# A change to a kernel

A Trainium2 kernel in Tile. Each change is traced through the code before it is run; then its result is given, and at the end why.

## The inputs

From the reference program:

~~~python
D_MODEL = 1024
BATCH = 1
SEQ = 256
DEPTH = 2
CTX_LEN = 256
GRID_W = 64
N_BRANCH = 3
BRANCH_W = 512
MLA_HEADS = 8
MLA_NOPE = 64
MLA_ROPE = 32
MLA_QK = MLA_NOPE + MLA_ROPE
MLA_V = BRANCH_W // MLA_HEADS
MLA_Q_LORA = 256
MLA_KV_LORA = 128
GLA_HEADS = 4
GLA_DK = (D_MODEL // 2) // GLA_HEADS
GLA_DV = BRANCH_W // GLA_HEADS
GLA_GATE_RANK = 16
GLA_GATE_NORMALIZER = 16.0
RET_HEADS = 4
RET_DK = BRANCH_W // RET_HEADS
RET_DV = BRANCH_W // RET_HEADS
D_FF = 2816
CONV_W = 3
CHUNK = 64
Q_BLOCK = 128
ROPE_THETA = 10000.0
RET_THETA = 10000.0
EPS = 1e-6
F32 = jnp.float32
N_IN = sum(width for _, width in IN_LAYOUT)
CTX_SIDE = ('mla_kv', 'mla_kr', 'gla_k', 'gla_v', 'gla_rf', 'gla_rb', 'ret_k', 'ret_v')
QUERY_SIDE = ('mla_q', 'gla_q', 'gla_g', 'ret_q', 'ret_g', 'gate_mla', 'gate_gla', 'gate_ret')
kernel_name = 'hybrid_mla_gla_retention_dit_block'
_drawn_inputs = setup_inputs
def setup_inputs(seed: int = 0) -> dict:
    key = jax.random.key(seed)
    ks = iter(jax.random.split(key, 32))
    def nrm(shape, scale):
        return scale * jax.random.normal(next(ks), shape, F32)
    def gain(shape):
        return 1.0 + nrm(shape, 0.02)
    L, D = DEPTH, D_MODEL
    ret_base = jnp.log(-jnp.log1p(-(2.0 ** (-5.0 - jnp.arange(RET_HEADS, dtype=F32)))))
    return {
        'x': nrm((BATCH, SEQ, D), 1.0),
        'c': nrm((BATCH, D), 1.0),
        'ctx': nrm((BATCH, CTX_LEN, D), 1.0),
        'c_ctx': nrm((D,), 1.0),
        'w_ada': nrm((L, D, 6 * D), 0.5 * D ** -0.5),
        'b_ada': nrm((L, 6 * D), 0.02),
        'norm1_w': gain((L, D)),
        'norm2_w': gain((L, D)),
        'w_in': nrm((L, D, N_IN), D ** -0.5),
        'b_gate': nrm((L, N_BRANCH, D), 0.02),
        'mla_q_norm_a': gain((L, MLA_Q_LORA)),
        'mla_w_qb': nrm((L, MLA_Q_LORA, MLA_HEADS * MLA_QK), MLA_Q_LORA ** -0.5),
        'mla_kv_norm_a': gain((L, MLA_KV_LORA)),
        'mla_w_kvb': nrm((L, MLA_KV_LORA, MLA_HEADS * (MLA_NOPE + MLA_V)), MLA_KV_LORA ** -0.5),
        'mla_q_norm': gain((L, MLA_QK)),
        'mla_k_norm': gain((L, MLA_QK)),
        'gla_w_gk2': nrm((L, 2, GLA_GATE_RANK, GLA_HEADS * GLA_DK), GLA_GATE_RANK ** -0.5),
        'gla_b_gk': nrm((L, 2, GLA_HEADS * GLA_DK), 0.1),
        'gla_o_norm': gain((L, GLA_DV)),
        'ret_decay': ret_base + nrm((L, 2, RET_HEADS), 0.01),
        'w_branch': nrm((L, N_BRANCH, BRANCH_W, D), BRANCH_W ** -0.5),
        'w_out': nrm((L, D, D), D ** -0.5),
        'w_ffn_in': nrm((L, D, 2 * D_FF), D ** -0.5),
        'w_dw': nrm((L, CONV_W, D_FF), CONV_W ** -0.5),
        'b_dw': nrm((L, D_FF), 0.02),
        'w_ffn_out': nrm((L, D_FF, D), D_FF ** -0.5),
    }
def setup_inputs(seed=0):
    import zlib
    import numpy as np
    out = dict(_drawn_inputs(seed))
    spreads = {}
    factors = {'norm1_w': 6.446,
     'norm2_w': 5.993,
     'b_gate': 8.0,
     'mla_q_norm_a': 8.0,
     'mla_kv_norm_a': 8.0,
     'mla_q_norm': 8.0,
     'mla_k_norm': 8.0,
     'gla_b_gk': 7.675,
     'gla_o_norm': 8.0,
     'b_dw': 8.0}
    for name, (base, spread) in spreads.items():
        noise = np.random.default_rng([zlib.crc32(name.encode()), seed]).standard_normal(out[name].shape)
        drawn = base * np.exp(spread * noise) if base else spread * noise
        out[name] = jnp.asarray(drawn.astype(out[name].dtype))
    for name, factor in factors.items():
        out[name] = (out[name] * factor).astype(out[name].dtype)
    return out
~~~

## The kernel

This version passes the check below. Parts that the changes do not touch are left out, as marked.

~~~python
import math
from contextlib import ExitStack, nullcontext
import numpy as np
import concourse.bass as bass
import concourse.tile as tile
from concourse import mybir
from concourse._compat import with_exitstack
F32 = mybir.dt.float32
F32R = mybir.dt.float32r
BF16 = mybir.dt.bfloat16
I32 = mybir.dt.int32
U8 = mybir.dt.uint8
AF = mybir.ActivationFunctionType
ALU = mybir.AluOpType
AX = mybir.AxisListType
D = 1024
KD = 8
L = 2
T = 512
NH_MLA, NOPE, ROPE, QK = 8, 64, 32, 96
NH = 4
DK = 128
CHUNK = 64
DFF = 2816
NFF = DFF // 128
FF_SPLIT = (0, 7, 14, 22)
EPS = 1e-6
ROPE_PERM = list(range(0, 8)) + list(range(16, 24)) + list(range(8, 16)) + list(range(24, 32))
C_MQ, C_MKV, C_MKR = 0, 256, 384
C_GQ, C_GK, C_GV, C_GG = 416, 928, 1440, 1952
C_RF = 2464
C_RQ, C_RK, C_RV, C_RG = 2496, 3008, 3520, 4032
C_GATE = 4544
P_N1, P_N2, P_BG, P_QNA, P_KVNA, P_BGK, P_ON = 0, 8, 16, 40, 42, 43, 51
P_WDW, P_BDW, P_QN, P_KN, P_RD, P_QNR, P_KNR = 52, 118, 140, 141, 142, 150, 182
P_BADA = 214
NPAR = 262
K_ID, K_R, K_COS, K_SIN, K_C32, K_S32 = 0, 128, 640, 1152, 1664, 1728
K_SEL = 1792
NCST = 1794
# ... lines 41 to 43 left out
    def inputs(k, q, vg, p):
        return ([("b", k, 2 * p + h) for h in range(2)] + [("b", q, 2 * p + h) for h in range(2)]
                + [("vg", vg, p, i) for i in range(4)])
# ... lines 47 to 56 left out
    if l:
        for f in range(NFF):
            u += [("ffg", f), ("ffu", f)] + ([("fot", f - 2)] if f > 1 else [])
        return u + [("fot", NFF - 2), ("fot", NFF - 1)]
    for a, b in zip(FF_SPLIT[:-1], FF_SPLIT[1:]):
        for f in range(a, b):
            u += [("ffg", f), ("ffu", f)] if f == 0 or f > a else [("ffu", f)]
        u += [("ffg", b)] if b < NFF else []
        u += [("fo", a, f) for f in range(8)]
    return u
FO = [(a, b - a) for a, b in zip(FF_SPLIT, FF_SPLIT[1:])]
def unit_cols(u):
    return 896 if u[0] == "mla" else 128 * dict(FO)[u[1]] if u[0] == "fo" else 1024
UNITS = list(dict.fromkeys(unit_order(0) + unit_order(1)))
UIDX = {u: i for i, u in enumerate(UNITS)}
NU = len(UNITS)
SEQ = [(l, u) for l in range(L) for u in unit_order(l)]
LATE = len(unit_order(0))
SPLIT_IN_U = {SEQ.index(x) for x in [(0, ("wo", 4)), (0, ("fo", FF_SPLIT[2], 4)), (0, ("ffg", 0))]}
@with_exitstack
def kernel_body(ctx, tc, wu, wad0, wadT, crow, hin, cond, cst, msk, par, wqb, wkvb, wgk2, out, dbg=None):
    nc = tc.nc
    PE, ACT, DVE, POOL = nc.tensor, nc.scalar, nc.vector, nc.gpsimd
    PS = bass.MemoryType.PSUM
    cpool = ctx.enter_context(tc.tile_pool(name="cpool", bufs=1))
    wp = ctx.enter_context(tc.tile_pool(name="wp", bufs=3))
    ap = ctx.enter_context(tc.tile_pool(name="ap", bufs=2))
    up = ctx.enter_context(tc.tile_pool(name="up", bufs=25))
    s1 = ctx.enter_context(tc.tile_pool(name="s1", bufs=8))
    t2 = ctx.enter_context(tc.tile_pool(name="t2", bufs=4))
    st = ctx.enter_context(tc.tile_pool(name="st", bufs=16))
    pm = ctx.enter_context(tc.tile_pool(name="pm", bufs=4, space=PS))
    pd = ctx.enter_context(tc.tile_pool(name="pd", bufs=4, space=PS))
    cnt = [0]
    def nm(s):
        cnt[0] += 1
        return f"{s}{cnt[0]}"
    def U(shape, dt=F32):
        return up.tile(shape, dt, tag="u", name=nm("u"))
    def TT(shape, dt=F32):
        return up.tile(shape, dt, tag="u", name=nm("t"))
    def T2(shape, dt=F32):
        return t2.tile(shape, dt, tag="t2", name=nm("s"))
    def T3(shape, dt=F32):
        return t2.tile(shape, dt, tag="t3", bufs=7, name=nm("y"))
    def S1(shape, dt=F32):
        return s1.tile(shape, dt, tag="s1", name=nm("x"))
    def ST(n, dt=F32):
        return st.tile([128, n], dt, tag="st", name=nm("st"))
    def PM(shape=(128, 512)):
        return pm.tile(list(shape), F32, tag="m", name=nm("pm"))
    def PD(shape=(128, 512)):
        return pd.tile(list(shape), F32, tag="d", name=nm("pd"))
    cs = cpool.tile([128, NCST], F32, name="cs")
    craw = ST(16)
# ... lines 112 to 114 left out
    def load_h(s):
        hs = [U([128, 4, 256]) for _ in range(2)]
        for b in range(2):
            nc.sync.dma_start(out=hs[b], in_=hin[s, b])
        return hs
    h = {s: load_h(s) for s in (1, 0)}
    pr = [cpool.tile([128, NPAR], F32, name=f"pr{l}") for l in range(L)]
    nc.sync.dma_start(out=pr[0], in_=par[0])
    mk = cpool.tile([128, 2, 128], U8, name="mk")
    onh, bgh = [], []
    def load_rest():
# ... lines 126 to 128 left out
        DVE.tensor_copy(out=mk, in_=mkf)
        nc.sync.dma_start(out=cs[:, K_R:K_C32], in_=cst[:, K_R:K_C32])
        nc.sync.dma_start(out=pr[1], in_=par[1])
        for l in range(L):
            o = cpool.tile([128, 1], F32, name=f"onh{l}")
            POOL.tensor_scalar(out=o, in0=pr[l][:, P_ON:P_ON + 1], scalar1=0.5, scalar2=None, op0=ALU.mult)
            onh.append(o)
        for l in range(L):
            o = cpool.tile([128, 24], F32, name=f"bgh{l}")
# ... lines 138 to 145 left out
    resetf = cpool.tile([128, 512], BF16, name="resetf")
    POOL.memset(resetf, 1.0)
    POOL.memset(resetf.rearrange("p (c t) -> p c t", t=CHUNK)[:, :, 0:1], 0.0)
    wones = cpool.tile([128, 128], BF16, name="wones")
    POOL.memset(wones, 1.0)
    ones = cpool.tile([128, 128], F32, name="ones")
    POOL.memset(ones, 1.0)
    ones_r = cpool.tile([128, 128], F32R, name="ones_r")
    ACT.activation(out=ones_r, in_=ones, func=AF.Copy)
    lnc = cpool.tile([128, 1], F32, name="lnc")
    POOL.memset(lnc, -0.5 * math.log(DK))
    def rsqrt(ss, n, scale):
        v, y, t = ST(n), ST(n, I32), ST(n)
        DVE.tensor_scalar(out=v, in0=ss, scalar1=scale, scalar2=EPS, op0=ALU.mult, op1=ALU.add)
        DVE.tensor_scalar(out=y, in0=v.bitcast(I32), scalar1=1, scalar2=None, op0=ALU.logical_shift_right)
        DVE.tensor_scalar(out=y, in0=y, scalar1=-1.0, scalar2=float(0x5F3759DF), op0=ALU.mult, op1=ALU.add)
        yf = y.bitcast(F32)
        r = ST(n)
        for i in range(3):
            DVE.tensor_tensor(out=t, in0=yf, in1=yf, op=ALU.mult)
            DVE.scalar_tensor_tensor(out=t, in0=t, scalar=-0.5, in1=v, op0=ALU.mult, op1=ALU.mult)
            DVE.scalar_tensor_tensor(out=(r if i == 2 else yf), in0=t, scalar=1.5, in1=yf, op0=ALU.add, op1=ALU.mult)
        return r
# ... lines 169 to 186 left out
    RS = -1.0 / 8192
    paced = [None]
    def split(hi, lo, src):
        ACT.activation(out=hi, in_=src, func=AF.Copy)
        paced[0] = DVE.tensor_tensor(out=lo, in0=src, in1=hi.bitcast(F32), op=ALU.subtract)
    def mm3(o, lh, ll, rh, rl, start, stop, **kw):
        PE.matmul(o, lh, rh, start=start, stop=False, **kw)
        PE.matmul(o, lh, rl, start=False, stop=False, **kw)
        PE.matmul(o, ll, rh, start=False, stop=stop, **kw)
    def mm2(ps, lh, ll, r, n, first, last):
        if last:
            PE.matmul(ps[:, :n], ll, r[0], start=False, stop=False)
        PE.matmul(ps[:, :2 * n].rearrange("p (x t) -> p x t", x=2), lh, r[2], start=first, stop=last)
        if not last:
            PE.matmul(ps[:, :n], ll, r[0], start=False, stop=False)
    def add_halves(out, ps):
        ACT.activation(out=out, in_=ps[:, 256:512], func=AF.Copy)
        DVE.tensor_tensor(out=out, in0=ps[:, :256], in1=out, op=ALU.add)
    def both(x, k, a, b):
        return x[:, 0, k, a:b], x[:, 1, k, a:b], x[:, :, k, a:b]
    raws, loaded = {}, {}
    used = [0]
    def wdma(i):
        if i >= len(SEQ) or i in raws or i in loaded:
            return
        l, u = SEQ[i]
        n = unit_cols(u)
        late = i - LATE
        if late >= 0 and late % 5 >= 3:
            raws[i] = ap.tile([128, 1024], F32, tag="ar", name=nm("raw")), n
        else:
            raws[i] = wp.tile([128, 1024], F32, tag="raw", name=nm("raw")), n
        nc.sync.dma_start(out=raws[i][0][:, :n], in_=wu[l, UIDX[u], :, :n])
    def wload(i):
# ... lines 221 to 223 left out
        raw, n = raws.pop(i)
        if i in SPLIT_IN_U:
            hi, lo = U([128, 1024], F32R), U([128, 1024], F32R)
        elif i >= LATE + 30 and i % 4 == 3:
            hi, lo = (ap.tile([128, 1024], F32R, tag=f"cr{s}", bufs=1, name=nm("w")) for s in range(2))
        else:
            hi = wp.tile([128, 1024], F32R, tag="wh", bufs=3, name=nm("wh"))
            lo = wp.tile([128, 1024], F32R, tag="wl", bufs=3, name=nm("wl"))
# ... lines 232 to 234 left out
    def wunit(l, key):
        i = used[0]
        assert SEQ[i] == (l, key), (SEQ[i], l, key)
        used[0] += 1
        wload(i)
        wload(i + 1)
        return loaded.pop(i)
    clk = [0.0]
    l_now = [0]
    LAT = (1.00, 1.00)
    queues = {"side": [], "bg": []}
    def step(lane):
        try:
            cost, lat = next(lane["g"][0])
        except StopIteration:
            lane["g"].pop(0)
            return 0
        clk[0] += cost
        lane["ready"] = clk[0] + lat * LAT[l_now[0]]
        return cost
    def lanes():
        for q in queues.values():
            while q and not any(ln["g"] for ln in q[0]):
                q.pop(0)
            if q:
                yield from (ln for ln in q[0] if ln["g"])
    def run_ready(limit=1e9):
        while limit > 0:
            ln = next((x for x in lanes() if x["ready"] <= clk[0]), None)
            if ln is None:
                return
            limit -= step(ln)
    def tick(ns):
        clk[0] += ns
        run_ready(ns * SIDE[0])
    def put(q, *gens, delay=2092):
        stage = [{"g": list(g), "ready": clk[0] + delay} for g in gens]
        queues[q].append(stage)
        return stage
    def finish(stage):
        while any(ln["g"] for ln in stage):
            ls = list(lanes())
            if not any(ln["g"] for ln in stage):
                break
            ln = min(ls, key=lambda x: x["ready"])
            clk[0] = max(clk[0], ln["ready"])
            step(ln)
    cnd = cpool.tile([128, KD, 32], F32, name="cnd")
    POOL.memset(cnd, 0.0)
    cth = ST(16)
    ACT.activation(out=cth, in_=craw, func=AF.Tanh, scale=0.5)
    DVE.tensor_scalar(out=cth, in0=cth, scalar1=1.0, scalar2=0.5, op0=ALU.add, op1=ALU.mult)
    DVE.tensor_tensor(out=cnd[:, :, 0:2], in0=craw.rearrange("p (k s) -> p k s", s=2),
                      in1=cth.rearrange("p (k s) -> p k s", s=2), op=ALU.mult)
    junk = ap.tile([128, 1024], BF16, tag="aj", bufs=1, name="junk")
    crows = []
    def cond_rows():
        for s in range(2):
            r_ = ap.tile([128, 1024], F32, tag=f"cr{s}", bufs=1, name=f"crow{s}")
            nc.sync.dma_start(out=r_, in_=crow[s:s + 1, :].to_broadcast([128, 1024]))
            th = ap.tile([128, 1024], F32, tag="ar", name=nm("ar"))
            ACT.activation(out=th, in_=r_, func=AF.Tanh, scale=0.5)
            DVE.tensor_scalar(out=th, in0=th, scalar1=1.0, scalar2=0.5, op0=ALU.add, op1=ALU.mult)
            DVE.tensor_tensor(out=r_, in0=r_, in1=th, op=ALU.mult)
            crows.append(r_)
    ada = {}
    modT = [cpool.tile([128, 6, KD, 2], F32, name=f"modT{l}") for l in range(L)]
    def bias_cols(l, m, f0, f1, ns):
        return pr[l][:, P_BADA + 8 * m + f0:P_BADA + 8 * m + f1].unsqueeze(2).to_broadcast([128, f1 - f0, ns])
    def ada_cols(l, m, pace):
        ns = 2 if l == 0 or m < 2 else 1
        part = st.tile([128, KD, 2, 2], F32, tag="part", bufs=2, name=nm("part"))
        for f in range(KD):
            raw = ap.tile([128, 1024], F32, tag="ar", name=nm("ar"))
            nc.sync.dma_start(out=raw, in_=wadT[l, m, f])
            for s in range(ns):
                for i in range(2):
                    sl = slice(512 * i, 512 * i + 512)
                    with tc.issue_after(paced[0].ins):
                        DVE.scalar_tensor_tensor(out=junk[:, sl], in0=raw[:, sl], scalar=1.0, in1=crows[s][:, sl], op0=ALU.mult,
# ... lines 315 to 317 left out
        DVE.tensor_tensor(out=md, in0=part[:, :, :ns, 0], in1=part[:, :, :ns, 1], op=ALU.add)
        DVE.tensor_tensor(out=md, in0=md, in1=bias_cols(l, m, 0, 8, ns), op=ALU.add)
    def put_ada(l, ms, pace, delay):
        for i, m in enumerate(ms):
            ada[l, m] = put("bg", [ada_cols(l, m, pace)], delay=delay)
    def drain(l, *ms):
        for key in [(l, m) for m in ms]:
            if key not in ada:
                continue
            while ada[key][0]["g"]:
                step(next(st for st in queues["bg"] if st[0]["g"])[0])
    def mod_cols(l, which):
        drain(l, *((0, 1), (3, 4))[which])
        c0, w0 = (0, P_N1) if which == 0 else (3, P_N2)
        ns = 1 if l and which else 2
        A = st.tile([128, KD, 2], F32, tag="modA", bufs=2, name=nm("modA"))
        DVE.scalar_tensor_tensor(out=A[:, :, :ns], in0=modT[l][:, c0 + 1, :, :ns], scalar=1.0,
                                 in1=pr[l][:, w0:w0 + 8].unsqueeze(2).to_broadcast([128, KD, ns]),
                                 op0=ALU.add, op1=ALU.mult)
        return A, modT[l][:, c0]
    def new_aT():
        return [U([128, 2, 1, 512], F32R) for _ in range(KD)]
    def add_square(acc, hx):
        if acc[1]:
            sq = T2([128, 512])[:, :256]
            ACT.activation(out=sq, in_=hx, func=AF.Square)
            DVE.tensor_tensor(out=acc[0], in0=acc[0], in1=sq, op=ALU.add)
        else:
            ACT.activation(out=acc[0], in_=hx, func=AF.Square)
        acc[1] += 1
    def inv_rms(acc, rb):
        ps = PD()
        for j in range(2):
            PE.matmul(ps[:, j:j + 1], acc[:, j * 128:(j + 1) * 128], ones[:, 0:1], start=True, stop=True)
        dg = T2([128, 2, 128])
        for j, r in enumerate(rsqrt1([ps[:, j:j + 1] for j in range(2)])):
            ins = DVE.tensor_scalar(out=dg[:, j], in0=ident, scalar1=r, scalar2=RS, op0=ALU.mult, op1=ALU.mult)
        yield 670, 2651
        PE.matmul(rb, ones, dg.rearrange("p j t -> p (j t)"), start=True, stop=True)
        yield 65, 0
        return ins
    def norm_block(hx, A_, B_, rb, hi, lo):
        x = T2([128, 512])[:, :256]
        DVE.scalar_tensor_tensor(out=x, in0=hx, scalar=A_, in1=rb, op0=ALU.mult, op1=ALU.mult)
        ACT.activation(out=hi, in_=x, func=AF.Identity, bias=B_)
        return DVE.scalar_tensor_tensor(out=lo, in0=x, scalar=B_, in1=hi.bitcast(F32), op0=ALU.add, op1=ALU.subtract)
    def norm_half(s, acc, A, B, aT, raw=None):
        rb = PD()[:, :256]
        yield from inv_rms(acc[0], rb)
        if raw:
            raw["r"] = S1([128, 256])
            ACT.activation(out=raw["r"], in_=rb, func=AF.Copy)
            raw["evac"]()
        for f in range(8):
            hi, lo = aTs(aT, f, 256 * s, 256 * s + 256)
            norm_block(h[s][f // 4][:, f % 4], A[:, f, s:s + 1], B[:, f, s:s + 1], rb, hi, lo)
        yield 0, 2878
    def aTs(aT, k, a, b):
        return aT[k][:, 0, 0, a:b], aT[k][:, 1, 0, a:b]
    SIDE = [2.00]
    ATT_W = 2
    def bunit(l, key, rhs, n0, nk=KD, merge=False):
        hi, lo = wunit(l, key)
        ps = PM()
        for k in range(nk):
            r = rhs(k, 0, n0)
            lh, ll = hi[:, k * 128:(k + 1) * 128], lo[:, k * 128:(k + 1) * 128]
            if merge:
                mm2(ps, lh, ll, r, n0, k == 0, k == nk - 1)
            else:
                mm3(ps[:, :n0], lh, ll, r[0], r[1], k == 0, k == nk - 1)
            tick(3 * n0 / 2.4)
        return ps
    def bsplit(l, keys, rhs, nk=KD, halves=(1, 0), before=None, after=None):
        us = [(wunit(l, key), PM()) for key in keys]
        def product(s, hi, lo, ps, ks):
            a, b = 256 * s, 256 * s + 256
            for k in ks:
                ah, al = rhs(k, a, b)[:2]
                mm3(ps[:, a:b], hi[:, k * 128:(k + 1) * 128], lo[:, k * 128:(k + 1) * 128], ah, al, k == 0, k == nk - 1)
                tick(3 * (b - a) / 2.4)
        for s in halves:
# ... lines 400 to 410 left out
    def agroup(l, keys, aT, tiles, lhs=None, w=512, cols=None, hook=None):
# ... lines 412 to 414 left out
            for n, t in enumerate(tiles):
                c0, c1 = cols(t) if cols else (0, w)
                o = pss[t][:, :c1 - c0]
                for kk in range(2):
                    k = 2 * key[-1] + kk
                    ah, al = lhs(k, t) if lhs else aTs(aT, k, t * 128, (t + 1) * 128)
                    wh, wl = hi[:, kk * w + c0:kk * w + c1], lo[:, kk * w + c0:kk * w + c1]
                    first, last = (i == 0 and kk == 0), (i == len(keys) - 1 and kk == 1)
                    PE.matmul(o, ah, wh, start=first, stop=False)
                    PE.matmul(o, ah, wl, start=False, stop=False)
                    PE.matmul(o, al, wh, start=False, stop=last)
                tick(6 * (c1 - c0) / 2.4)
                if hook:
                    hook(i, n + 1)
        return pss
    def mla_prepare(l):
        S = {}
        S["w"] = []
        for src, n, tag in ((wkvb[l], 1024, "cr0"), (wqb[l, 0], 768, "cr1"), (wqb[l, 1], 768, None)):
            raw = ap.tile([128, n], F32, tag="ar", name=nm("raw"))
            hi = ap.tile([128, n], F32R, tag=tag, bufs=1, name=nm("w")) if tag else TT([128, n], F32R)
            lo = TT([128, n], F32R)
            nc.sync.dma_start(out=raw, in_=src)
            for c in range(0, n, 512):
                sl = slice(c, min(n, c + 512))
                split(hi[:, sl], lo[:, sl], raw[:, sl])
            S["w"].append((hi, lo))
        S["kT"] = [U([128, 2, 512]) for _ in range(4)]
        S["v"] = [U([128, 2, 512]) for _ in range(2)]
        S["rT"] = cpool.tile([96, 512], F32R, tag="rT", name=nm("rT"))
        S["qT"] = {}
        p = pr[l]
        ct = cpool.tile([128, 2, 2, 2, 32], F32, tag="ropet", name=nm("ropet"))
        wl = cpool.tile([128, 4], F32, tag="ropew", name=nm("ropew"))
        for i, c0 in enumerate((P_QNR, P_KNR)):
            w = p[:, c0:c0 + 32]
            wsw = w.rearrange("p (x d) -> p x d", x=2)[:, ::-1, :]
            for t in range(2):
                POOL.tensor_tensor(out=ct[:, i, t, 0], in0=c32[:, t], in1=w, op=ALU.mult)
                POOL.tensor_tensor(out=ct[:, i, t, 1].rearrange("p (x d) -> p x d", x=2),
                                   in0=s32[:, t].rearrange("p (x d) -> p x d", x=2), in1=wsw, op=ALU.mult)
        for c in (0, 2):
            POOL.tensor_scalar(out=wl[:, c:c + 1], in0=p[:, P_QN:P_QN + 1], scalar1=QK ** -0.5, scalar2=None, op0=ALU.mult)
            POOL.tensor_copy(out=wl[:, c + 1:c + 2], in_=p[:, P_KN:P_KN + 1])
        POOL.memset(wl[64:96, 0:1], QK ** -0.5)
        POOL.memset(wl[64:96, 1:2], 1.0)
        S["ct"], S["wl"] = ct, wl
        return S
    def mla_prep_tile(l, S, t, ps, with_q):
        p = pr[l]
        mt = T3([128, 512])
        ACT.activation(out=mt[:, (0 if with_q else 256):448], in_=ps[:, :(448 if with_q else 192)], func=AF.Copy)
        DVE.tensor_copy(out=mt[:, 448:512].rearrange("p (a b) -> p a b", a=2),
                        in_=mt[:, 416:448].unsqueeze(1).to_broadcast([128, 2, 32]))
        junk = T3([128, 512])
        kr2 = ST(1)
        ss = ST(2)
        if with_q:
            ACT.activation(out=junk[:, 0:256], in_=mt[:, 0:256], func=AF.Square, scale=1.0 / 16, accum_out=ss[:, 0:1])
        else:
            POOL.memset(ss, 1.0)
        ACT.activation(out=junk[:, 256:384], in_=mt[:, 256:384], func=AF.Square, scale=128 ** -0.5, accum_out=ss[:, 1:2])
        ACT.activation(out=junk[:, 384:416], in_=mt[:, 384:416], func=AF.Square, accum_out=kr2)
        r = rsqrt(ss, 2, 1.0)
        if with_q:
            DVE.tensor_scalar(out=mt[:, 0:256], in0=mt[:, 0:256], scalar1=r[:, 0:1], scalar2=None, op0=ALU.mult)
        DVE.tensor_scalar(out=mt[:, 256:384], in0=mt[:, 256:384], scalar1=r[:, 1:2], scalar2=None, op0=ALU.mult)
# ... lines 482 to 489 left out
        for i in ((0, 1, 2) if with_q else (2,)):
            src = tps[:, i * 128:(i + 1) * 128]
            w = p[:, P_QNA + i:P_QNA + i + 1] if i < 2 else p[:, P_KVNA:P_KVNA + 1]
            ACT.activation(out=cT[:, i], in_=src, func=AF.Copy, scale=w)
            DVE.scalar_tensor_tensor(out=cL[:, i], in0=src, scalar=w, in1=cT[:, i].bitcast(F32), op0=ALU.mult, op1=ALU.subtract)
        rT = S["rT"][:, t * 128:(t + 1) * 128]
        ACT.activation(out=rT, in_=tps[0:96, 384:512], func=AF.Copy)
        DVE.tensor_tensor(out=rT[64:96], in0=tps[64:96, 384:512], in1=rT[64:96].bitcast(F32), op=ALU.subtract)
        yield 172, 2628
        ssq = ST(16)
# ... lines 500 to 502 left out
        wh, wl = S["w"][0]
        mm3(psk, cT[:, 2], cL[:, 2], wh[:, 0:512], wl[:, 0:512], True, True)
        j2 = T3([128, 512])
        ACT.activation(out=j2, in_=psk, func=AF.Square)
        DVE.tensor_reduce(out=ssq[:, 8:16], in_=j2.rearrange("p (h d) -> p h d", h=8), axis=AX.X, op=ALU.add)
        DVE.tensor_scalar(out=ssq[:, 8:16], in0=ssq[:, 8:16], scalar1=kr2, scalar2=None, op0=ALU.add)
        kn = TT([128, 8, 96])
        DVE.tensor_copy(out=kn[:, :, 0:64], in_=psk.rearrange("p (h d) -> p h d", h=8))
        yield 1411, 0
        psv = PD()
        mm3(psv, cT[:, 2], cL[:, 2], wh[:, 512:1024], wl[:, 512:1024], True, True)
        ACT.activation(out=S["v"][t // 2][:, t % 2, :], in_=psv, func=AF.Copy)
        yield 292, 0
        if with_q:
            qn = TT([128, 8, 96])
            for hf in range(2):
                psq = PD()
                for k in range(2):
                    qh, ql = (x[:, hf * 384:(hf + 1) * 384] for x in S["w"][1 + k])
                    mm3(psq[:, :384], cT[:, k], cL[:, k], qh, ql, k == 0, k == 1)
                j3 = T3([128, 384])
                ACT.activation(out=j3, in_=psq[:, :384], func=AF.Square)
# ... lines 525 to 529 left out
        ct, wl = S["ct"], S["wl"]
        def rope(x, i):
            a, b = ct[:, i, t, 0], ct[:, i, t, 1]
            t1 = T3([128, 8, 32])
            tt = T3([128, 8, 2, 16])
            n = x.shape[1]
            DVE.tensor_tensor(out=tt[:, :n], in0=x.rearrange("p h (x d) -> p h x d", x=2)[:, :, ::-1, :],
                              in1=b.rearrange("p (x d) -> p x d", x=2).unsqueeze(1).to_broadcast([128, n, 2, 16]), op=ALU.mult)
            DVE.tensor_tensor(out=t1[:, :n], in0=x, in1=a.unsqueeze(1).to_broadcast([128, n, 32]), op=ALU.mult)
            DVE.tensor_tensor(out=x, in0=t1[:, :n], in1=tt[:, :n].rearrange("p h x d -> p h (x d)"), op=ALU.add)
        kr = mt[:, 384:416].unsqueeze(1)
        if lat:
            rope(kr, 1)
        DVE.tensor_tensor(out=kn[:, :, 0:64], in0=kn[:, :, 0:64], in1=rs[:, 8:16].unsqueeze(2).to_broadcast([128, 8, 64]), op=ALU.mult)
        DVE.tensor_tensor(out=kn[:, :, 64:96], in0=mt[:, 384:416].unsqueeze(1).to_broadcast([128, 8, 32]),
                          in1=rs[:, 8:16].unsqueeze(2).to_broadcast([128, 8, 32]), op=ALU.mult)
        yield 0, (8000 if lat else 5175)
        if with_q:
            DVE.tensor_tensor(out=qn, in0=qn, in1=rs[:, 0:8].unsqueeze(2).to_broadcast([128, 8, 96]), op=ALU.mult)
            if lat:
                rope(qn[:, :, 64:96], 0)
        wcol = lambda i: wl[0:96, (i if lat else i + 2):(i if lat else i + 2) + 1]
        for hb in range(2):
            ps2 = PD()
            for i in range(4):
                PE.transpose(ps2[0:96, i * 128:(i + 1) * 128], kn[:, 4 * hb + i, :], ident)
            for q in range(2):
                ACT.activation(out=S["kT"][2 * hb + q][0:96, :, t * 128:(t + 1) * 128],
                               in_=ps2[0:96, q * 256:(q + 1) * 256].rearrange("p (h i) -> p h i", h=2), func=AF.Copy, scale=wcol(1))
            yield 440, (1294 if hb and with_q else 0)
        if with_q:
            qT = TT([96, 8, 128])
            for hb in range(2):
                ps2 = PD()
                for i in range(4):
                    PE.transpose(ps2[0:96, i * 128:(i + 1) * 128], qn[:, 4 * hb + i, :], ident)
                ACT.activation(out=qT[:, 4 * hb:4 * hb + 4], in_=ps2[0:96].rearrange("p (h i) -> p h i", h=4), func=AF.Copy, scale=wcol(0))
                yield 265, 508
            S["qT"][t] = qT
    def attend_tiles(S, tiles, y, width):
        acc = {}
        def pair(t, j):
            lat = t < 2
            nk = 4 if lat else 2
            k0 = 0 if lat else 256
            W = nk * 128
            kbase = 0 if lat else 2
            qT = S["qT"][t]
            Ps, PTs = [], []
            for i in range(2):
                h = 2 * j + i
                ps = PD()
                PE.matmul(ps[:, :W], qT[:, h, :], S["kT"][h // 2][0:96, h % 2, k0:k0 + W], start=True, stop=True)
                mx = ST(1)
                DVE.tensor_reduce(out=mx, in_=ps[:, :W], axis=AX.X, op=ALU.max, negate=True)
                P = T3([128, 512])
                sm = ST(1)
                ACT.activation(out=P[:, :W], in_=ps[:, :W], func=AF.Exp, bias=mx, accum_out=sm)
                DVE.reciprocal(out=sm, in_=sm)
                DVE.tensor_scalar(out=P[:, :W], in0=P[:, :W], scalar1=sm, scalar2=None, op0=ALU.mult)
                Ps.append(P)
                yield 1.69 * W, (0 if i == 0 else 3149 if lat else 2200)
            for P in Ps:
                pst = PD()
                for k in range(nk):
                    PE.transpose(pst[:, k * 128:(k + 1) * 128], P[:, k * 128:(k + 1) * 128], ident)
                PT = T3([128, 4, 128])
                ACT.activation(out=PT[:, :nk], in_=pst[:, :W].rearrange("p (k i) -> p k i", i=128), func=AF.Copy)
                PTs.append(PT)
                yield 109 * nk, 1000
            if t not in acc:
                acc[t] = [PD((128, 4, 128)), 4]
            psy = acc[t][0]
            for k in range(nk):
                kk = kbase + k
                for i in range(2):
                    h = 2 * j + i
                    PE.matmul(psy[64 * i:64 * i + 64, j, :], S["v"][kk // 2][:, kk % 2, h * 64:(h + 1) * 64], PTs[i][:, k],
                              start=(k == 0), stop=(k == nk - 1), tile_position=(0, 64 * i))
            acc[t][1] -= 1
            if acc[t][1] == 0:
                for pp in range(2):
                    split(y[pp][0][:, :, t * 128:(t + 1) * 128], y[pp][1][:, :, t * 128:(t + 1) * 128], psy[:, 2 * pp:2 * pp + 2])
                del acc[t]
            yield 240 * nk + 190, 0
        return [[[pair(t, j) for j in range(i, 4, width)] for i in range(width)] for t in tiles]
    def new_y(nq, n=2, dt=F32):
        if nq == 512:
            return [U([128, 2, 512], dt) for _ in range(n)]
        ys = [U([128, 4, 256], dt) for _ in range(n // 2)]
        return [ys[i // 2][:, 2 * (i % 2):2 * (i % 2) + 2] for i in range(n)]
    def head_norm(l, psy, g, y, wcol):
        junk = T3([128, 2, 2, 128])
        ss = ST(4)
        ACT.activation(out=junk, in_=psy, func=AF.Square)
        DVE.tensor_reduce(out=ss, in_=junk.rearrange("p t h d -> p (t h) d"), axis=AX.X, op=ALU.add)
# ... lines 626 to 633 left out
        for h in range(2):
            for t in range(2):
                PE.transpose(pst[:, h, t * 128:(t + 1) * 128], yt[:, t, h], ident)
        ACT.activation(out=y[0], in_=pst, func=AF.Copy, scale=wcol)
        DVE.scalar_tensor_tensor(out=y[1], in0=pst, scalar=wcol, in1=y[0].bitcast(F32), op0=ALU.mult, op1=ALU.subtract)
        yield 100, 0
    def gla(l, p, M, rT, with_ctx_q, y):
        w2r, w2 = T3([96, 2, 256]), T3([96, 2, 256], F32R)
        nc.sync.dma_start(out=w2r, in_=wgk2[l, :, :, 256 * p:256 * (p + 1)])
        ACT.activation(out=w2, in_=w2r, func=AF.Copy)
        DVE.tensor_tensor(out=w2[32:64], in0=w2r[32:64], in1=w2[32:64].bitcast(F32), op=ALU.subtract)
        la = []
        for d in range(2):
            x = U([128, 2, 512])
            mneg = TT([128, 2, 512])
            for hh in range(2):
                pz = PD()
                PE.matmul(pz, w2[:, d, hh * 128:(hh + 1) * 128], rT, start=True, stop=True)
                c0 = P_BGK + 4 * d + 2 * p + hh
                b = pr[l][:, c0:c0 + 1]
                ACT.activation(out=x[:, hh], in_=pz, func=AF.Abs, bias=b)
                DVE.tensor_scalar(out=mneg[:, hh], in0=pz, scalar1=b, scalar2=0.0, op0=ALU.add, op1=ALU.min)
                yield 0, 2000
            ex = ACT.activation(out=x, in_=x, func=AF.Exp, scale=-1.0)
            la.append((x, mneg))
        for d in range(2):
            x, mneg = la[d]
            ln = ACT.activation(out=x, in_=x, func=AF.Ln, bias=1.0)
            if d == 0:
                tc.add_manual_dep(ln.ins, ex.ins.name, mybir.DependencyInfo(mybir.DependencyClass.NoSync, mybir.DependencyReason.DATA),
                                  reason="both Exp before the first Ln")
        yield 0, 0
        for d in range(2):
            x, mneg = la[d]
            DVE.tensor_tensor(out=x, in0=x, in1=mneg, op=ALU.subtract)
            for hh in range(2):
                seg = x[:, hh]
# ... lines 671 to 678 left out
        for d in range(2):
            e = ST(16).rearrange("p (h c) -> p h c", h=2)
            ACT.activation(out=e, in_=last[d].rearrange("p h c o -> p h (c o)"), func=AF.Exp, scale=-1.0 / 16)
            dc.append(e)
        d2 = []
# ... lines 684 to 688 left out
        def halves(x):
            return x.rearrange("p h (t c j) -> p h t c j", t=2, c=2)
        Sst = [None, None]
        for s in (1, 0):
            with_q = s == 0 or with_ctx_q
            v = M["vg"][s][:, 0]
            kk = M["kq"][s][:, 0]
            sl = slice(256 * s, 256 * s + 256)
            order = [(0, 1), (1, 0)]
            need = [order[d] if s else order[d][:1] for d in range(2)]
            def by_chunk(d, t0, nt, c):
                x = dc[d][:, :, 4 * s:4 * s + 4].rearrange("p h (t c) -> p h t c", c=2)
                return x[:, :, t0:t0 + nt, c:c + 1].to_broadcast([128, 2, nt, CHUNK])
            kds, kcs, kdT = [], [], []
            for d in range(2):
# ... lines 704 to 712 left out
                DVE.tensor_tensor(out=kd.rearrange("p h (c t) -> p h c t", t=CHUNK), in0=ch[d][:, :, 4 * s:4 * s + 4],
                                  in1=lx.to_broadcast([128, 2, 4, CHUNK]), op=ALU.subtract)
                ACT.activation(out=kd, in_=kd, func=AF.Exp, scale=1.0 / 16)
                if with_q:
                    kc = S1([128, 2, 2, CHUNK])
# ... lines 718 to 727 left out
            for d in range(2):
# ... lines 729 to 731 left out
                for i, t in enumerate(need[d]):
                    for h in range(2):
                        PE.transpose(pst[:, i, h], kds[d][:, h, t * 128:(t + 1) * 128], ident)
                ACT.activation(out=kt[:, :nt], in_=pst[:, :nt], func=AF.Copy)
                yield 218 * nt, (0 if d == 0 else 1000)
                kdT.append(kt)
# ... lines 738 to 740 left out
            for i in range(1 + s):
                for d in range(2):
                    t = need[d][i]
                    for h in range(2):
                        PE.matmul(inc[d][:, i, h], kdT[d][:, i, h], v[:, t, h * 128:(h + 1) * 128], start=True, stop=True)
            for i in range(2):
                for d in range(2):
# ... lines 748 to 752 left out
                    if Sst[d] is None:
                        ACT.activation(out=ns, in_=inc[d][:, i], func=AF.Copy)
                    else:
                        for h in range(2):
# ... lines 757 to 763 left out
            for d in range(2):
                e = T3([128, 2, 256])
                ACT.activation(out=e, in_=la[d][:, :, sl], func=AF.Exp, scale=-1.0 / 16, bias=lnc)
                ev, qv = halves(e), halves(M["kq"][s][:, 1])
                q2 = S1([128, 2, 2, CHUNK])
# ... lines 769 to 776 left out
                e = T3([128, 2, 256])
                ACT.activation(out=e, in_=la[d][:, :, sl], func=AF.Exp, scale=1.0 / 16)
                DVE.tensor_tensor(out=e, in0=e, in1=kk, op=ALU.mult)
                ki.append(e)
# ... lines 781 to 783 left out
            for t in range(2):
                for h in range(2):
                    def block(d, kind):
                        cj, cq = (1 - d, 1 - d) if kind == 1 else (d, d if kind == 0 else 1 - d)
                        j0, i0 = 64 * cj, 64 * cq
                        lhs = kcs[d][:, h, t] if kind == 2 else ki[d][:, h, t * 128 + j0:t * 128 + j0 + 64]
                        rhs = qd[d][:, h, t * 128 + i0:t * 128 + i0 + 64] if kind == 0 else qs[d][:, h, t]
                        PE.matmul(psa[d][j0:j0 + 64, t, h, i0:i0 + 64], lhs, rhs, start=True, stop=True, tile_position=(0, j0))
                    for d, kind in ((0, 0), (0, 1), (0, 2), (1, 0), (1, 1), (1, 2)):
                        block(d, kind)
            for d in range(2):
                av, pv = At.rearrange("p t h i -> p (t h) i"), psa[d].rearrange("p t h i -> p (t h) i")
                for r0 in (0, 64):
                    sl_ = slice(r0, r0 + 64)
                    DVE.copy_predicated(out=av[sl_, :, sl_], mask=mk[sl_, d, sl_].unsqueeze(1).to_broadcast([64, 4, 64]), data=pv[sl_, :, sl_])
                sj, si = slice(64 * d, 64 * d + 64), slice(64 - 64 * d, 128 - 64 * d)
                ACT.activation(out=av[sj, :, si], in_=pv[sj, :, si], func=AF.Copy)
            yield 1600, 1029
            psy = PD((128, 2, 2, 128))
            n = 0
            for t in range(2):
                for h in range(2):
                    ds = [d for d in range(2) if start[d][t] is not None]
                    PE.matmul(psy[:, t, h], At[:, t, h], v[:, t, h * 128:(h + 1) * 128], start=True, stop=not ds)
                    for d in ds:
                        PE.matmul(psy[:, t, h], qd[d][:, h, t * 128:(t + 1) * 128], start[d][t][:, h], start=False, stop=(d == ds[-1]))
# ... lines 810 to 812 left out
    def ret_decay(l):
        lg = st.tile([128, 2, 4], F32, tag="lg", bufs=2, name=nm("lg"))
        nlg = st.tile([128, 2, 4], F32, tag="nlg", bufs=2, name=nm("nlg"))
        b256 = st.tile([128, 2, 4], F32, tag="b256", bufs=2, name=nm("b256"))
        ACT.activation(out=nlg, in_=pr[l][:, P_RD:P_RD + 8].rearrange("p (d h) -> p d h", d=2), func=AF.Exp)
        DVE.tensor_scalar(out=lg, in0=nlg, scalar1=-1.0, scalar2=None, op0=ALU.mult)
        DVE.tensor_scalar(out=b256, in0=lg, scalar1=256.0, scalar2=-0.5 * math.log(DK), op0=ALU.mult, op1=ALU.add)
        return lg, nlg, b256
# ... lines 821 to 860 left out
    half = cpool.tile([128, 1], F32, name="half")
# ... lines 862 to 866 left out
    def ordered():
        return tc.issue_after(seg[-1].ins) if seg else nullcontext()
    def warm(n):
        for _ in range(n):
            with ordered():
                seg.append(PE.matmul(wps, wones, resetf, start=True, stop=True))
# ... lines 873 to 886 left out
        ps = PD()
# ... lines 888 to 893 left out
    def inv_diag(sums):
        dg = [T2([128, 2, 128]) for _ in range(2)]
        for x, r in zip([dg[1][:, 0], dg[1][:, 1], dg[0][:, 0], dg[0][:, 1]], rsqrt1(sums)):
            DVE.tensor_scalar(out=x, in0=ident, scalar1=r, scalar2=RS, op0=ALU.mult, op1=ALU.mult)
        return dg
    def broadcast(s, dg):
        with ordered():
            seg.append(PE.matmul(rb0[:, 256 * s:256 * s + 256], ones, dg.rearrange("p j t -> p (j t)"), start=True, stop=True))
    def load_ada0(b):
        rs = []
        for i in range(4):
            raw = U([128, 1024])
            nc.sync.dma_start(out=raw, in_=wad0[b, i])
            rs.append(raw)
        return rs
# ... lines 909 to 919 left out
        ps = PD()
# ... lines 921 to 935 left out
    def first_mod(b):
# ... lines 937 to 949 left out
        A = ST(4).rearrange("p (f s) -> p f s", s=2)
        DVE.scalar_tensor_tensor(out=A, in0=md[:, 1], scalar=1.0,
                                 in1=pr[0][:, P_N1 + f0:P_N1 + f0 + 2].unsqueeze(2).to_broadcast([128, 2, 2]),
                                 op0=ALU.add, op1=ALU.mult)
# ... lines 954 to 974 left out
    def first_hook(i, n):
        if n == 2:
            first_mod(i + 1)
        elif n == 4:
            first_ada(i + 2)
    def a_rhs(aT):
        return lambda k, a, b: both(aT[k], 0, a, b)
    def mixer_store(full):
        if full:
            return {"kq": [U([128, 2, 2, 256]) for _ in range(2)], "vg": [U([128, 2, 2, 256]) for _ in range(2)]}
        kv = U([128, 2, 2, 256])
        return {"kq": [U([128, 2, 2, 256]), kv[:, 0:1]], "vg": [None, kv[:, 1:2]]}
    def mixer_inputs(l, p, ck, cq, cvg, aT, nq, evac, M=None, done=()):
        ns = nq // 256
        M = M or mixer_store(ns == 2)
# ... lines 990 to 1010 left out
    def evac_gla(ps, dst):
        for s, d in enumerate(dst):
            ACT.activation(out=d, in_=ps[:, s * 256:(s + 1) * 256], func=AF.Copy)
    def evac_ret(ps, dst):
        n0 = 256 * len(dst)
        t1, tq = T2([128, 512]), T2([128, 512])
        DVE.tensor_tensor(out=t1[:, :n0], in0=ps[:, :n0], in1=cosT[:, :n0], op=ALU.mult)
        DVE.tensor_tensor(out=tq[0:64, :n0], in0=ps[64:128, :n0], in1=sinT[0:64, :n0], op=ALU.mult)
        DVE.tensor_tensor(out=tq[64:128, :n0], in0=ps[0:64, :n0], in1=sinT[64:128, :n0], op=ALU.mult)
        for s, d in enumerate(dst):
            DVE.tensor_tensor(out=d, in0=t1[:, s * 256:(s + 1) * 256], in1=tq[:, s * 256:(s + 1) * 256], op=ALU.add)
    for l in range(L):
# ... lines 1023 to 1028 left out
        if not full:
            MG = [mixer_store(False), mixer_store(False)]
# ... lines 1031 to 1036 left out
        S = mla_prepare(l)
# ... lines 1038 to 1048 left out
        for p_ in range(2):
            M = mixer_inputs(l, p_, C_GK, C_GQ, C_GV, aT, nq, evac_gla, MG[p_], done[p_])
# ... lines 1051 to 1054 left out
        def gates(n, i):
            sg = {}
            for f in (2 * i, 2 * i + 1):
                ps = bunit(l, ("gate", n, f), a_rhs(aT), nq, merge=not full and n > 0)
                sg[f] = m[i][:, f % 2, :nq] if n == 0 else T2([128, 512])[:, :nq]
                if not full and n > 0:
                    add_halves(sg[f], ps)
                    ps = sg[f]
                ACT.activation(out=sg[f], in_=ps[:, :nq], func=AF.Tanh, scale=0.5, bias=bgh[l][:, 8 * n + f:8 * n + f + 1])
            return sg
# ... lines 1065 to 1094 left out
        for p_ in range(2):
            M = mixer_inputs(l, p_, C_RK, C_RQ, C_RV, aT, nq, evac_ret)
# ... lines 1097 to 1163 left out
        def token_major():
            hs = []
            for t in range(2):
                x = U([128, 1024])
                for i in range(2):
                    pt = PD((128, 4, 128))
                    for j in range(4):
                        PE.transpose(pt[:, j], h[0][i][:, j, t * 128:(t + 1) * 128], ident)
                    ACT.activation(out=x[:, 512 * i:512 * i + 512], in_=pt.rearrange("p j t -> p (j t)"), func=AF.Copy)
                    yield 440, 800
                hs.append(x)
            last["h"] = hs
# ... lines 1176 to 1200 left out
        raw = None
# ... lines 1202 to 1211 left out
        def gate_act(f, pg):
            cv = T2([128, 512])
            ACT.activation(out=cv[:, :nq], in_=pg[:, :nq], func=AF.Identity, scale=p[:, P_WDW + 22 + f:P_WDW + 23 + f],
                           bias=p[:, P_BDW + f:P_BDW + f + 1])
            c3 = cv[:, :nq].rearrange("p (s t) -> p s t", t=256)
            g3 = pg[:, :nq].rearrange("p (s t) -> p s t", t=256)
            DVE.scalar_tensor_tensor(out=c3[:, :, 1:256], in0=g3[:, :, 0:255], scalar=p[:, P_WDW + f:P_WDW + f + 1],
                                     in1=c3[:, :, 1:256], op0=ALU.mult, op1=ALU.add)
            DVE.scalar_tensor_tensor(out=c3[:, :, 0:255], in0=g3[:, :, 1:256], scalar=p[:, P_WDW + 44 + f:P_WDW + 45 + f],
                                     in1=c3[:, :, 0:255], op0=ALU.mult, op1=ALU.add)
            ACT.activation(out=cv[:, :nq], in_=cv[:, :nq], func=AF.Gelu_apprx_tanh)
            return cv
        def ffn_in(key):
            merged = not full and key[1] > 3
            ps = bunit(l, key, a_rhs(aT), nq, merge=merged)
            if not merged:
                return ps
            z = S1([128, 256])
            add_halves(z, ps)
            return z
# ... lines 1232 to 1235 left out
            def raw_rhs(k, a, b):
                return [raw[x][k // 3][:, k % 3, a:b] for x in "hl"]
            first, made = {}, {}
            def evac_raw():
                for key in [k for k in made if "r" in raw]:
                    ps = made.pop(key)
                    z, c = S1([128, 256]), ST(2)
                    ACT.activation(out=c, in_=ps[:, 256:258], func=AF.Copy)
                    DVE.tensor_tensor(out=z, in0=ps[:, :256], in1=raw["r"], op=ALU.mult)
                    ACT.activation(out=z, in_=z, func=AF.Identity, bias=c[:, 0:1])
                    first[key] = z
# ... lines 1247 to 1294 left out
def _c(a):
    return np.ascontiguousarray(a, dtype=np.float32)
def host_inputs(inp):
# ... lines 1298 to 1300 left out
    def colmajor(w, c0):
        return w[:, c0:c0 + 128].reshape(8, 128, 128).transpose(1, 0, 2).reshape(128, 1024)
    def rowpair(w, i, c0, n):
        return w[256 * i:256 * (i + 1), c0:c0 + n].reshape(2, 128, n).transpose(1, 0, 2).reshape(128, 2 * n)
# ... lines 1305 to 1353 left out
    cst[:, K_COS:K_COS + 512] = np.tile(np.cos(ang), (2, 1))
# ... lines 1355 to 1358 left out
    ar = ((tok // 64).astype(np.float32)[:, None] * inv[None]).astype(np.float32)
    ac = ((tok % 64).astype(np.float32)[:, None] * inv[None]).astype(np.float32)
    C = np.concatenate([np.cos(ar), np.cos(ac), np.cos(ar), np.cos(ac)], 1)
# ... lines 1362 to 1366 left out
    same = (j // CHUNK) == (i // CHUNK)
    msk = np.stack([same & (j <= i), same & (j > i)], 1).astype(np.float32)
    par = np.zeros((L, 128, NPAR), np.float32)
    def put(c0, a):
        par[:, :, c0:c0 + a.shape[2]] = a
    def cols(a):
        return a.reshape(L, -1, 128).transpose(0, 2, 1)
# ... lines 1374 to 1396 left out
    wgk2 = np.tile(wgk2, (1, 3, 1, 1))
    return {"wu": wu, "wad0": _c(wad0), "wadT": _c(wadT), "crow": _c(crow), "hin": _c(hin), "cond": _c(cond), "cst": cst, "msk": msk, "par": par,
            "wqb": _c(wqb), "wkvb": _c(wkvb), "wgk2": wgk2}
def kernel(**inputs):
    import concourse.bacc as _bacc
    from concourse.bass_utils import run_bass_kernel_spmd as _run
    arrays = host_inputs(inputs)
    nc = _bacc.Bacc("TRN2", target_bir_lowering=False, num_devices=1)
    args = [nc.dram_tensor(f"in_{k}_dram", a.shape, mybir.dt.from_np(a.dtype), kind="ExternalInput").ap()
            for k, a in arrays.items()]
    out = nc.dram_tensor("out_0_dram", (2, 128, 1024), F32, kind="ExternalOutput").ap()
    with tile.TileContext(nc) as tc:
        kernel_body(tc, *args, out)
    r = _run(nc, [{f"in_{k}_dram": a for k, a in arrays.items()}], core_ids=[0])
    return r.results[0]["out_0_dram"].reshape(1, 256, 1024)
~~~

## The check

Each version is built for the chip and then run in the instruction-level simulator with its race detector on. The run must end, and the outputs must be finite and agree with the reference within bounds. A version can fail by a data race, a semaphore race, a deadlock, NaN or inf, wrong values, a read of memory that it has not written, or a refusal by the build. The simulator fills memory that was never written with NaN and refuses most reads of bytes that still belong to an earlier tile. Tile gives a tile its slot at its first write; tiles of one tag take their slots in the order in which the code first writes them, while other ready work may be reordered; a deadlock over slots is found when the kernel is built.

## Change 1, to the kernel above

~~~diff
--- before.py
+++ after.py
@@ -81,7 +81,7 @@
     cpool = ctx.enter_context(tc.tile_pool(name="cpool", bufs=1))
     wp = ctx.enter_context(tc.tile_pool(name="wp", bufs=3))
     ap = ctx.enter_context(tc.tile_pool(name="ap", bufs=2))
-    up = ctx.enter_context(tc.tile_pool(name="up", bufs=25))
+    up = ctx.enter_context(tc.tile_pool(name="up", bufs=26))
     s1 = ctx.enter_context(tc.tile_pool(name="s1", bufs=8))
     t2 = ctx.enter_context(tc.tile_pool(name="t2", bufs=4))
     st = ctx.enter_context(tc.tile_pool(name="st", bufs=16))
~~~

### Trace

1. The diff has one hunk. `up = ctx.enter_context(tc.tile_pool(name="up", bufs=25))` becomes `bufs=26`. It touches the SBUF pool `up`, whose only printed tag is `u`, reached through `U(...)` and `TT(...)`. No PSUM pool, instruction, operand, index or explicit semaphore is altered.

2. Size of the added slot. The largest printed `u` tiles, such as `U([128, 1024])`, `U([128, 4, 256])`, `U([128, 2, 512])` and `U([128, 2, 1, 512], F32R)`, are each 1024 × 4 = 4096 bytes per partition. `kn` is 8·96·4 = 3072 and `qT` is 8·128·4 = 4096. The pool grows from 25·4096 = 102400 to 26·4096 = 106496 bytes.

3. Does it still fit? The Trainium skill gives 224 KiB active less 16 KiB of descriptor scratch, about 208 KiB or 212992 bytes per partition. Printed `cpool` tiles, with tiny ones rounded to 32 bytes:
 - `cs` 1794·4 = 7176, `pr` 2·1048 = 2096, `mk` 256.
 - `onh` 64, `bgh` 192, `resetf` 1024, `wones` 256.
 - `ones` 512, `ones_r` 512, `lnc` 32, `cnd` 1024.
 - `modT` 2·384 = 768, `rT` 2048, `ropet` 1024, `ropew` 32, `half` 32.
 The sum is 17048.

4. The other SBUF pools:
 - `wp`: tags `raw`, `wh`, `wl`, three slots of 4096 each, 36864.
 - `ap`: `ar` 2·4096, `cr0` and `cr1` 4096 each, `aj` 2048, giving 18432.
 - `s1`: printed tiles are 1024 bytes, such as `S1([128, 256])`, so 8192.
 - `t2`: tag `t2` 4·2048 = 8192 and tag `t3` 7·2048 = 14336, giving 22528.
 - `st`: tag `st` 16·64 = 1024, `part` 2·128, `modA` 2·64, and `lg`, `nlg`, `b256` 6·32, giving 1600.

5. Total before: 17048 + 36864 + 18432 + 102400 + 8192 + 22528 + 1600 = 207064. After: 211160. The margin against about 212,800 is about 1,650 bytes. That covers printed tiles only. `load_rest`, `rsqrt1`, `ret`, `first_mod`, `gate_row` and `project_tokens` are partly left out, and a further persistent tile or tag of 2 KiB in them would overflow. The passing version bounds the unseen allocations at roughly 5,750 bytes; it does not bound them at about 1,650. The printed lines therefore show a fit, with an open remainder.

6. Could a hidden tile already enlarge a shared tag? If `s1` held 2048-byte tiles, the earlier total would be 215256, above the limit, so that is excluded. A 4096-byte `t2` or `t3` tile would add 8192 or 14336 and is excluded too. Only a small extra tag or another `cpool` tile remains possible.

7. Can one more slot create a deadlock? Trips by first write: `u` tiles 1 to 25 formerly took free slots and tile 26 needed a release. Now tile 26 also takes a free slot, and tile 27 is the first that needs a release. For a middle tile n, at most 26 predecessors may be live instead of 25. First writes within tag `u` keep code order, so every wait on a slot asks for no more releases than before. The other tags keep their counts.

8. Does the schedule change expose a race? Work writing a `u` tile can become ready earlier. Tile derives semaphores from each tile's accesses and slot releases, so an earlier start into a fresh slot conflicts with no older reader. The explicit edges, such as `tc.issue_after(paced[0].ins)`, `tc.issue_after(seg[-1].ins)` and `tc.add_manual_dep(ln.ins, ex.ins.name, ...)`, order later traced instructions behind earlier ones and are untouched.

9. Could stale or unwritten bytes be read through the new slot? A tile reading only what its own writes cover is independent of the slot. In `mla_prep_tile`, `kn[:, :, 0:64]` is filled from `psk` and `kn[:, :, 64:96]` from `mt` before `PE.transpose(... kn[:, 4 * hb + i, :], ident)`. In `attend_tiles`, `S["kT"]` is read at `[0:96]`, the rows the preparation writes. Neither access depends on how many slots exist.

10. Weighing: arithmetic and order of values are unchanged, and slot pressure only eases. The riskiest item is the added 4096 bytes, closed for printed tiles by 211160 against about 212,800. Ranked first among possible failures is a build refusal for space, should omitted lines hold more than about 1,650 bytes of extra tiles. No printed line shows that, so the forecast is a pass with a real reservation.

Verdict before the run: it passes the check (chance of passing: 62 in 100).

### Result

The version passed the check.

## Why change 1 passed

A near version deadlocked:

~~~text
DeadlockException: Deadlock detected!
Tile u1690_9435 (needed by I-9760, InstActivation from kernel.py::561) is waiting for a slot of tag 'u' of pool 'up' (bufs=25); all of that tag's slots are held by t1680_9410, t1683_9418, t1685_9425, t1686_9426, u1096_5421, u1097_5422, u1539_8505, u1540_8506, u1541_8507, u1542_8508, u1543_8509, u1544_8510, u1545_8511, u1546_8512, u1623_9025, u1624_9026, u1625_9027, u1626_9028, u1687_9432, u1688_9433, u1689_9434, u1691_9436, u1692_9437, u1693_9438, u1696_9441.
[cut]
~~~

From that version to this one:

~~~diff
--- before.py
+++ after.py
@@ -82,5 +82,5 @@
     wp = ctx.enter_context(tc.tile_pool(name="wp", bufs=3))
     ap = ctx.enter_context(tc.tile_pool(name="ap", bufs=2))
-    up = ctx.enter_context(tc.tile_pool(name="up", bufs=25))
+    up = ctx.enter_context(tc.tile_pool(name="up", bufs=26))
     s1 = ctx.enter_context(tc.tile_pool(name="s1", bufs=8))
     t2 = ctx.enter_context(tc.tile_pool(name="t2", bufs=4))
@@ -440,7 +440,5 @@
                 split(hi[:, sl], lo[:, sl], raw[:, sl])
             S["w"].append((hi, lo))
-        S["fine"] = l == 1
-        S["kT"] = [U([128, 2, 512], F32R if S["fine"] else F32) for _ in range(4)]
-        S["kL"] = [U([128, 2, 512], F32R) for _ in range(4)] if S["fine"] else None
+        S["kT"] = [U([128, 2, 512]) for _ in range(4)]
         S["v"] = [U([128, 2, 512]) for _ in range(2)]
         S["rT"] = cpool.tile([96, 512], F32R, tag="rT", name=nm("rT"))
@@ -557,26 +555,16 @@
                 PE.transpose(ps2[0:96, i * 128:(i + 1) * 128], kn[:, 4 * hb + i, :], ident)
             for q in range(2):
-                kh = S["kT"][2 * hb + q][0:96, :, t * 128:(t + 1) * 128]
-                x = ps2[0:96, q * 256:(q + 1) * 256].rearrange("p (h i) -> p h i", h=2)
-                ACT.activation(out=kh, in_=x, func=AF.Copy, scale=wcol(1))
-                if S["fine"]:
-                    kl = S["kL"][2 * hb + q][0:96, :, t * 128:(t + 1) * 128]
-                    DVE.scalar_tensor_tensor(out=kl, in0=x, scalar=wcol(1), in1=kh.bitcast(F32), op0=ALU.mult, op1=ALU.subtract)
+                ACT.activation(out=S["kT"][2 * hb + q][0:96, :, t * 128:(t + 1) * 128],
+                               in_=ps2[0:96, q * 256:(q + 1) * 256].rearrange("p (h i) -> p h i", h=2), func=AF.Copy, scale=wcol(1))
             yield 440, (1294 if hb and with_q else 0)
         if with_q:
-            qT = TT([96, 8, 128], F32R if S["fine"] else F32)
-            qL = TT([96, 8, 128], F32R) if S["fine"] else None
+            qT = TT([96, 8, 128])
             for hb in range(2):
                 ps2 = PD()
                 for i in range(4):
                     PE.transpose(ps2[0:96, i * 128:(i + 1) * 128], qn[:, 4 * hb + i, :], ident)
-                hs = slice(4 * hb, 4 * hb + 4)
-                x = ps2[0:96].rearrange("p (h i) -> p h i", h=4)
-                ACT.activation(out=qT[:, hs], in_=x, func=AF.Copy, scale=wcol(0))
-                if S["fine"]:
-                    DVE.scalar_tensor_tensor(out=qL[:, hs], in0=x, scalar=wcol(0), in1=qT[:, hs].bitcast(F32),
-                                             op0=ALU.mult, op1=ALU.subtract)
+                ACT.activation(out=qT[:, 4 * hb:4 * hb + 4], in_=ps2[0:96].rearrange("p (h i) -> p h i", h=4), func=AF.Copy, scale=wcol(0))
                 yield 265, 508
-            S["qT"][t] = qT, qL
+            S["qT"][t] = qT
     def attend_tiles(S, tiles, y, width):
         acc = {}
@@ -587,15 +575,10 @@
             W = nk * 128
             kbase = 0 if lat else 2
-            qT, qL = S["qT"][t]
+            qT = S["qT"][t]
             Ps, PTs = [], []
             for i in range(2):
                 h = 2 * j + i
                 ps = PD()
-                kh = S["kT"][h // 2][0:96, h % 2, k0:k0 + W]
-                if S["fine"]:
-                    kl = S["kL"][h // 2][0:96, h % 2, k0:k0 + W]
-                    mm3(ps[:, :W], qT[:, h, :], qL[:, h, :], kh, kl, True, True)
-                else:
-                    PE.matmul(ps[:, :W], qT[:, h, :], kh, start=True, stop=True)
+                PE.matmul(ps[:, :W], qT[:, h, :], S["kT"][h // 2][0:96, h % 2, k0:k0 + W], start=True, stop=True)
                 mx = ST(1)
                 DVE.tensor_reduce(out=mx, in_=ps[:, :W], axis=AX.X, op=ALU.max, negate=True)
~~~

The place most likely to break was the supply of `up` slots while `mla_prep_tile` first writes the `kT` tiles of layer 1.

The near version kept a second set, `S["kL"] = [U([128, 2, 512], F32R) for _ in range(4)] if S["fine"] else None`. Its refusal names `u1690`, needed by an `InstActivation`. The hunk's numbering puts that line at `ACT.activation(out=kh, ...)`. Creation order makes `u1687` to `u1690` the `kT` tiles, `u1691` to `u1694` `kL`, and `u1695`, `u1696` `v`.

All 25 slots were held, three of them by `u1691`, `u1692` and `u1693`, already written through `kl`. Those tiles are read later, in `attend_tiles`, by `mm3(ps[:, :W], qT[:, h, :], qL[:, h, :], kh, kl, True, True)`, so their slots could not come back first.

The present line `S["kT"] = [U([128, 2, 512]) for _ in range(4)]` has no such partner, so those three slots are not claimed. The kernel already passed so with `bufs=25`; `bufs=26` adds one slot, and the build found room for it. No run of the old `kL` code with 26 is shown.

The deciding rule, from the message, is that a first write waits while every slot of its tag is held.

On a chip. No chip run of this version is shown, and a pass in the simulator leaves that open.

The trace in hindsight. The forecast was right. Step 7 decided it: one more slot on an unchanged order of first writes can only ease waits.

One false count, step 7: "at most 26 predecessors may be live instead of 25". The tile being admitted needs a slot itself, so the figures are 25 instead of 24; the near run was blocked by exactly 25 holders. The conclusion stands.

The byte sums add up as the trace wrote them: 17048 for `cpool`, 207064 before, 211160 after, about 1,650 left. Step 3 rounded only the tiny tiles to 32 bytes; `cs` and the two `pr` tiles rounded the same way add 40, which leaves about 1,600. Steps 3 to 5 covered printed tiles only and rested on left-out lines for the remainder; the build settles that open doubt, since the extra 4096 bytes fitted. Step 5 lists `ret`, `gate_row` and `project_tokens` as partly left out, but those names occur nowhere in the printed code. Step 6 is false where it says "Only a small extra tag or another `cpool` tile remains possible": a left-out `ST(64)` would enlarge tag `st` by 16·192 = 3072 bytes, which the earlier margin of roughly 5,750 allows and the later one of about 1,650 does not.

To carry over. When a pool's `bufs` alone rises, add up the space and check that no order of first writes moved; when long-lived partner tiles join a shared tag, count the slots held at each first write, since their later readers keep those slots taken.
